# Sample-token logits layout in the stick-breaking layer, and the queue and timing of the gMLP value read-back

A Trainium2 kernel in Tile, reviewed for correctness before it was run.

## The reference

~~~python
import jax, jax.numpy as jnp
from jax import lax
import numpy as np
D_MODEL = 2048
BATCH = 1
SEQ = 256
DEPTH = 2
DEC_BATCH = 1
DEC_SEQ = 32
PAST_LEN = 128
CHUNK = 64
N_MIXERS = 2
N_A_LAYERS = (DEPTH + 1) // 2
N_B_LAYERS = DEPTH // 2
EXPAND = 2
GM_WIDTH = EXPAND * D_MODEL
GM_BLOCK = 128
GM_GROUPS = 16
GM_GROUP_DIM = GM_WIDTH // GM_GROUPS
SB_HEADS = 16
SB_HEAD_DIM = D_MODEL // SB_HEADS
SB_WIDTH = SB_HEADS * SB_HEAD_DIM
SB_Q_BLOCK = 128
NORM_EPS = 1e-6
LN_EPS = 1e-5
kernel_name = "stickbreak_gmlp_hybrid_stream_step"
def rms_norm(x, g):
    xf = x.astype(jnp.float32)
    y = xf * lax.rsqrt(jnp.mean(xf * xf, axis=-1, keepdims=True) + NORM_EPS)
    return (y * g.astype(jnp.float32)).astype(x.dtype)
def layer_norm(x, g, b):
    xf = x.astype(jnp.float32)
    mu = jnp.mean(xf, axis=-1, keepdims=True)
    xc = xf - mu
    var = jnp.mean(xc * xc, axis=-1, keepdims=True)
    y = xc * lax.rsqrt(var + LN_EPS) * g.astype(jnp.float32) + b.astype(jnp.float32)
    return y.astype(x.dtype)
def chunk_causal_mask(n):
    pos = jnp.arange(n)
    return (pos[None, :] // CHUNK) <= (pos[:, None] // CHUNK)
def gmlp_branch(h, w_in, ln_g, ln_b, w_s, b_s, w_out):
    bsz, seq_len, _ = h.shape
    blk = min(seq_len, GM_BLOCK)
    n_blk = seq_len // blk
    proj = jnp.einsum('bld,de->ble', h, w_in)
    u, v, z = jnp.split(proj, 3, axis=-1)
    u = jax.nn.gelu(u)
    v = layer_norm(jax.nn.gelu(v), ln_g, ln_b)
    w = w_s[:, :blk, :blk] * chunk_causal_mask(blk).astype(w_s.dtype)
    vb = v.reshape(bsz, n_blk, blk, GM_GROUPS, GM_GROUP_DIM)
    mixed = jnp.einsum('gts,bnsgc->bntgc', w, vb) + b_s[:, :blk].T[None, None, :, :, None]
    s = u * mixed.reshape(bsz, seq_len, GM_WIDTH)
    y = s * jax.nn.silu(z)
    return jnp.einsum('ble,ed->bld', y, w_out), v
def stick_breaking_attend(q, k, v, q_offset):
    tq = q.shape[1]
    scale = SB_HEAD_DIM ** -0.5
    outs = []
    for start in range(0, tq, SB_Q_BLOCK):
        stop = min(start + SB_Q_BLOCK, tq)
        n_keys = q_offset + stop
        qb = q[:, start:stop].astype(jnp.float32)
        kb = k[:, :n_keys].astype(jnp.float32)
        vb = v[:, :n_keys].astype(jnp.float32)
        logits = jnp.einsum('bqhd,bkhd->bhqk', qb, kb) * scale
        t_pos = q_offset + jnp.arange(start, stop)
        s_pos = jnp.arange(n_keys)
        strict = s_pos[None, :] < t_pos[:, None]
        log_fail = jnp.where(strict, jax.nn.log_sigmoid(-logits), 0.0)
        later_fail = lax.cumsum(log_fail, axis=3, reverse=True) - log_fail
        weights = jnp.where(strict, jnp.exp(jax.nn.log_sigmoid(logits) + later_fail), 0.0)
        outs.append(jnp.einsum('bhqk,bkhd->bqhd', weights, vb))
    return jnp.concatenate(outs, axis=1).astype(v.dtype)
def sb_branch(h, w_in, w_out, cache_k, cache_v):
    bsz, seq_len, _ = h.shape
    proj = jnp.einsum('bld,de->ble', h, w_in)
    q, k, v, z = jnp.split(proj, 4, axis=-1)
    q = q.reshape(bsz, seq_len, SB_HEADS, SB_HEAD_DIM)
    k = k.reshape(bsz, seq_len, SB_HEADS, SB_HEAD_DIM)
    v = v.reshape(bsz, seq_len, SB_HEADS, SB_HEAD_DIM)
    if cache_k is None:
        o = stick_breaking_attend(q, k, v, 0)
    else:
        k_all = jnp.concatenate([cache_k.astype(k.dtype), k], axis=1)
        v_all = jnp.concatenate([cache_v.astype(v.dtype), v], axis=1)
        o = stick_breaking_attend(q, k_all, v_all, cache_k.shape[1])
    y = o.reshape(bsz, seq_len, SB_WIDTH) * jax.nn.silu(z)
    return jnp.einsum('ble,ed->bld', y, w_out), k, v
def setup_inputs(seed: int = 0) -> dict:
    key = jax.random.key(seed)
    ks = jax.random.split(key, 16)
    f32 = jnp.float32
    x_prompt = jax.random.normal(ks[0], (BATCH, SEQ, D_MODEL), f32)
    x_sample = jax.random.normal(ks[1], (DEC_BATCH, DEC_SEQ, D_MODEL), f32)
    cache_sb_k = jax.random.normal(ks[2], (N_B_LAYERS, DEC_BATCH, PAST_LEN, SB_HEADS, SB_HEAD_DIM), f32)
    cache_sb_v = jax.random.normal(ks[3], (N_B_LAYERS, DEC_BATCH, PAST_LEN, SB_HEADS, SB_HEAD_DIM), f32)
    norm_g = 1.0 + 0.02 * jax.random.normal(ks[4], (DEPTH, D_MODEL), f32)
    final_norm_g = 1.0 + 0.02 * jax.random.normal(ks[5], (D_MODEL,), f32)
    gm_w_in = jax.random.normal(ks[6], (N_A_LAYERS, D_MODEL, 3 * GM_WIDTH), f32) * D_MODEL ** -0.5
    gm_ln_g = 1.0 + 0.02 * jax.random.normal(ks[7], (N_A_LAYERS, GM_WIDTH), f32)
    gm_ln_b = 0.02 * jax.random.normal(ks[8], (N_A_LAYERS, GM_WIDTH), f32)
    gm_w_s = jax.random.normal(ks[9], (N_A_LAYERS, GM_GROUPS, GM_BLOCK, GM_BLOCK), f32) * GM_BLOCK ** -0.5
    gm_b_s = 1.0 + 0.02 * jax.random.normal(ks[10], (N_A_LAYERS, GM_GROUPS, GM_BLOCK), f32)
    gm_w_out = jax.random.normal(ks[11], (N_A_LAYERS, GM_WIDTH, D_MODEL), f32) * GM_WIDTH ** -0.5
    sb_w_in = jax.random.normal(ks[12], (N_B_LAYERS, D_MODEL, 4 * SB_WIDTH), f32) * D_MODEL ** -0.5
    sb_w_out = jax.random.normal(ks[13], (N_B_LAYERS, SB_WIDTH, D_MODEL), f32) * SB_WIDTH ** -0.5
    return {"x_prompt": x_prompt, "x_sample": x_sample, "cache_sb_k": cache_sb_k, "cache_sb_v": cache_sb_v,
            "norm_g": norm_g, "final_norm_g": final_norm_g,
            "gm_w_in": gm_w_in, "gm_ln_g": gm_ln_g, "gm_ln_b": gm_ln_b, "gm_w_s": gm_w_s, "gm_b_s": gm_b_s,
            "gm_w_out": gm_w_out, "sb_w_in": sb_w_in, "sb_w_out": sb_w_out}
def reference(x_prompt, x_sample, cache_sb_k, cache_sb_v, norm_g, final_norm_g,
              gm_w_in, gm_ln_g, gm_ln_b, gm_w_s, gm_b_s, gm_w_out, sb_w_in, sb_w_out):
    xp, xs = x_prompt, x_sample
    gm_v_rows = []
    kp_rows, vp_rows, ks_rows, vs_rows = [], [], [], []
    for i in range(DEPTH):
        hp = rms_norm(xp, norm_g[i])
        hs = rms_norm(xs, norm_g[i])
        j = i // N_MIXERS
        if i % N_MIXERS == 0:
            dp, _ = gmlp_branch(hp, gm_w_in[j], gm_ln_g[j], gm_ln_b[j], gm_w_s[j], gm_b_s[j], gm_w_out[j])
            ds, v_new = gmlp_branch(hs, gm_w_in[j], gm_ln_g[j], gm_ln_b[j], gm_w_s[j], gm_b_s[j], gm_w_out[j])
            gm_v_rows.append(v_new)
        else:
            dp, kp, vp = sb_branch(hp, sb_w_in[j], sb_w_out[j], None, None)
            ds, kn, vn = sb_branch(hs, sb_w_in[j], sb_w_out[j], cache_sb_k[j], cache_sb_v[j])
            kp_rows.append(kp)
            vp_rows.append(vp)
            ks_rows.append(kn)
            vs_rows.append(vn)
        xp = xp + dp
        xs = xs + ds
    y_prompt = rms_norm(xp, final_norm_g)
    y_sample = rms_norm(xs, final_norm_g)
    k_prompt_new = jnp.stack(kp_rows)
    v_prompt_new = jnp.stack(vp_rows)
    k_sample_new = jnp.stack(ks_rows)
    v_sample_new = jnp.stack(vs_rows)
    gm_v_sample = jnp.stack(gm_v_rows)
    return (y_prompt, y_sample, k_prompt_new, v_prompt_new, k_sample_new, v_sample_new, gm_v_sample)
_first_inputs = setup_inputs
def setup_inputs(seed=0):
    import zlib
    import numpy as np
    out = dict(_first_inputs(seed))
    spreads = {}
    factors = {}
    for name, (base, spread) in spreads.items():
        noise = np.random.default_rng([zlib.crc32(name.encode()), seed]).standard_normal(out[name].shape)
        drawn = base * np.exp(spread * noise) if base else spread * noise
        out[name] = __import__('jax').numpy.asarray(drawn.astype(out[name].dtype))
    for name, factor in factors.items():
        out[name] = (out[name] * factor).astype(out[name].dtype)
    return out
_narrow_inputs = setup_inputs
def setup_inputs(seed=0):
    out = dict(_narrow_inputs(seed))
    wider = {'final_norm_g': 3.08, 'gm_ln_g': 3.18, 'gm_ln_b': 3.19, 'gm_b_s': 8.16}
    for name, times in wider.items():
        mean = out[name].mean()
        out[name] = (mean + times * (out[name] - mean)).astype(out[name].dtype)
    return out
_drawn_inputs = setup_inputs
def setup_inputs(seed=0):
    import zlib
    import numpy as np
    out = dict(_drawn_inputs(seed))
    spreads = {}
    factors = {}
    for name, (base, spread) in spreads.items():
        noise = np.random.default_rng([zlib.crc32(name.encode()), seed]).standard_normal(out[name].shape)
        drawn = base * np.exp(spread * noise) if base else spread * noise
        out[name] = __import__('jax').numpy.asarray(drawn.astype(out[name].dtype))
    for name, factor in factors.items():
        out[name] = (out[name] * factor).astype(out[name].dtype)
    return out
~~~

## The kernel before

This version passed the check below.

~~~python
from contextlib import ExitStack
import concourse.bass as bass
import concourse.tile as tile
from concourse import mybir
from concourse._compat import with_exitstack
F32 = mybir.dt.float32
F32R = mybir.dt.float32r
AF = mybir.ActivationFunctionType
ALU = mybir.AluOpType
P = 128
D = 2048
T = 288
TP = 256
TS = 32
GW = 4096
NG = 16
NH = 16
PAST = 128
KD = D // P
HK = 8
NORM_EPS = 1e-6
LN_EPS = 1e-5
SCALE = float(P) ** -0.5
LG = 448
LA = 256
LB = 288
LC = 416
NEG = -1e30
XW = 3 * P + T + 1
LN_EXP = "natural_log_exp_and_others"
@with_exitstack
def encoder(ctx, tc, first, xT, gcols, win1, wout1, win2, wout2, lngb, ws, bs, cache, yT, kT_o, vT_o, gmv_o):
    nc = tc.nc
    PS = bass.MemoryType.PSUM
    const = ctx.enter_context(tc.tile_pool(name="const", bufs=1))
    hp = ctx.enter_context(tc.tile_pool(name="hp", bufs=KD))
    vp = ctx.enter_context(tc.tile_pool(name="vp", bufs=NG))
    wr = ctx.enter_context(tc.tile_pool(name="wr", bufs=4))
    wsp = ctx.enter_context(tc.tile_pool(name="wsp", bufs=6))
    ps_acc = ctx.enter_context(tc.tile_pool(name="ps_acc", bufs=3, space=PS))
    ps_t = ctx.enter_context(tc.tile_pool(name="ps_t", bufs=2, space=PS))
    ps_l = ctx.enter_context(tc.tile_pool(name="ps_l", bufs=2, space=PS))
    ps_o = ctx.enter_context(tc.tile_pool(name="ps_o", bufs=1, space=PS))
    V, A, G, PE, SP = nc.vector, nc.scalar, nc.gpsimd, nc.tensor, nc.sync
    halves = []
    def queue(ap, n=2):
        for i in range(n):
            halves.append(ap[:, i * HK * P:(i + 1) * HK * P])
    NCT = GW // P
    for c in range(NCT):
        queue(win1[NCT + c])
    for part in range(2):
        for c in range(16 * part, 16 * part + 16):
            queue(win1[c])
            queue(win1[2 * NCT + c])
        for m in range(KD):
            queue(wout1[part, m])
    order2 = []
    for h in range(NH):
        order2 += [("k", h), ("q", h), ("v", h)]
        if h:
            order2.append(("z", h - 1))
    order2.append(("z", NH - 1))
    col2 = {"q": 0, "k": NH, "v": 2 * NH, "z": 3 * NH}
    for nm, h in order2:
        queue(win2[col2[nm] + h])
    for m in range(KD):
        queue(wout2[m])
    raws, parts = {}, {}
    nxt = {"load": 0, "split": 0, "mm": 0}
    LOAD_AHEAD, SPLIT_AHEAD = 7, 4
    def load_to(j):
        while nxt["load"] <= min(j, len(halves) - 1):
            i = nxt["load"]
            t = wr.tile([P, HK * P], F32, tag="raw", name="raw")
            SP.dma_start(out=t, in_=halves[i])
            raws[i] = t
            nxt["load"] += 1
    def split_to(j):
        while nxt["split"] <= min(j, len(halves) - 1):
            i = nxt["split"]
            load_to(i)
            raw = raws.pop(i)
            hi = wsp.tile([P, HK, P], F32R, tag="whi", name="whi")
            lo = wsp.tile([P, HK, P], F32R, tag="wlo", name="wlo")
            r3 = raw.rearrange("p (k c) -> p k c", k=HK)
            A.activation(out=hi, in_=r3, func=AF.Copy)
            V.tensor_tensor(out=lo, in0=r3, in1=hi.bitcast(F32), op=ALU.subtract)
            parts[i] = (hi, lo)
            nxt["split"] += 1
    events = {}
    step = [0]
    def at(s, when, fn):
        events.setdefault((s, when), []).append(fn)
    def fire(when):
        for fn in events.pop((step[0], when), []):
            fn()
    def products(ps, rhs, k, w, kk, first, last):
        hi, lo = w
        x = rhs[k]
        PE.matmul(ps, hi[:, kk, :], x[:, 0, :], start=first, stop=False)
        PE.matmul(ps, hi[:, kk, :], x[:, 1, :], start=False, stop=False)
        PE.matmul(ps, lo[:, kk, :], x[:, 0, :], start=False, stop=last)
    six = [True]
    def bank():
        i = step[0] % 6 if six[0] else 0
        if i < 3:
            return ps_acc.tile([P, T], F32, tag="acc", name="acc")
        if i < 5:
            return ps_l.tile([P, T], F32, tag="lg", name="accl")
        return ps_o.tile([P, T], F32, tag="o", name="acco")
    def project(rhs, nhalf=2, defer=False):
        fire("pre")
        ps = bank()
        n = nhalf * HK
        rest = None
        for b in range(nhalf):
            j = nxt["mm"]
            load_to(j + LOAD_AHEAD)
            split_to(j + SPLIT_AHEAD - (1 if defer else 0))
            w = parts.pop(j)
            for kk in range(HK):
                k = b * HK + kk
                if defer and k == n - 1:
                    def rest(w=w, k=k, kk=kk):
                        products(ps, rhs, k, w, kk, False, True)
                    continue
                products(ps, rhs, k, w, kk, k == 0, k == n - 1)
            nxt["mm"] += 1
        fire("post")
        step[0] += 1
        return ps, rest
    def rsqrt(out, v, tmp, src, scale, bias, bias_col):
        A.activation(out=tmp, in_=src, func=AF.Ln, scale=scale, bias=bias_col)
        V.tensor_scalar(out=v, in0=src, scalar1=scale, scalar2=bias, op0=ALU.mult, op1=ALU.add)
        A.activation(out=out, in_=tmp, func=AF.Exp, scale=-0.5)
        V.scalar_tensor_tensor(out=tmp, in0=out, scalar=-0.5, in1=out, op0=ALU.mult, op1=ALU.mult)
        V.tensor_tensor(out=tmp, in0=tmp, in1=v, op=ALU.mult)
        V.scalar_tensor_tensor(out=out, in0=tmp, scalar=1.5, in1=out, op0=ALU.add, op1=ALU.mult)
    def token_rstd(ps, pool, tags=("rv", "rt")):
        v = pool.tile([P, T], F32, tag=tags[0], name="rv")
        r = const.tile([P, T], F32, tag="rstd", name="rstd")
        t = pool.tile([P, T], F32, tag=tags[1], name="rt")
        rsqrt(r, v, t, ps, 1.0 / D, NORM_EPS, eps[:, 0:1])
        return r
    def token_sums(parts):
        ps = ps_t.tile([P, T], F32, tag="t", name="ss")
        for i, a in enumerate(parts):
            PE.matmul(ps, ones, a, start=i == 0, stop=i == len(parts) - 1)
        return ps
    with tc.manual_schedule():
        g_sb = const.tile([P, 3 * KD], F32, tag="gcols", name="g_sb")
        ones = const.tile([P, P], F32, tag="ones", name="ones")
        G.memset(ones, 1.0)
        eps = const.tile([P, 2], F32, tag="eps", name="eps")
        G.memset(eps[:, 0:1], NORM_EPS)
        G.memset(eps[:, 1:2], LN_EPS)
        def split_act(dst, src, scale):
            A.activation(out=dst[:, 0, :], in_=src, func=AF.Copy, scale=scale)
            V.scalar_tensor_tensor(
                out=dst[:, 1, :], in0=src, scalar=scale, in1=dst[:, 0, :].bitcast(F32),
                op0=ALU.mult, op1=ALU.subtract,
            )
        def split_plain(dst, src):
            A.activation(out=dst[:, 0, :], in_=src, func=AF.Copy)
            V.tensor_tensor(out=dst[:, 1, :], in0=src, in1=dst[:, 0, :].bitcast(F32), op=ALU.subtract)
        h = {}
        x1 = {}
        rstd = [None]
        with ExitStack() as l1:
            yp = l1.enter_context(tc.tile_pool(name="yp", bufs=16))
            tp = l1.enter_context(tc.tile_pool(name="tp", bufs=2))
            t1 = l1.enter_context(tc.tile_pool(name="t1", bufs=1))
            xw = []
            for k in range(KD):
                t = vp.tile([P, XW], F32, tag="v", name="xw")
                SP.dma_start(out=t, in_=first[k])
                xw.append(t)
            xs = [t[:, 3 * P:3 * P + T] for t in xw]
            SP.dma_start(out=g_sb, in_=gcols)
            warm = ps_t.tile([P, P], F32, tag="t", name="warm")
            for _ in range(10):
                PE.matmul(warm, ones, ones, start=True, stop=True)
            nxt["load"] = nxt["split"] = nxt["mm"] = 6
            load_to(9)
            ps3 = []
            for m in range(3):
                ps3.append(bank())
                step[0] += 1
            w3 = [(wsp.tile([P, HK, P], F32R, tag="whi", name="whi"),
                   wsp.tile([P, HK, P], F32R, tag="wlo", name="wlo")) for _ in range(6)]
            def w_split(k):
                r3 = xw[k][:, 0:3 * P].rearrange("p (m c) -> p m c", m=3)
                m = 0
                while m < 3:
                    i, j = divmod(3 * k + m, HK)
                    n = min(3 - m, HK - j)
                    hi, lo = (t[:, j:j + n, :] for t in w3[i])
                    yield r3[:, m:m + n, :], hi, lo
                    m += n
            for k in range(KD):
                h[k] = hp.tile([P, 2, T], F32R, tag="h", name="h")
                g = xw[k][:, 3 * P + T:XW]
                A.activation(out=h[k][:, 0, :], in_=xs[k], func=AF.Copy, scale=g)
                for src, hi, lo in w_split(k):
                    A.activation(out=hi, in_=src, func=AF.Copy)
                V.scalar_tensor_tensor(
                    out=h[k][:, 1, :], in0=xs[k], scalar=g, in1=h[k][:, 0, :].bitcast(F32),
                    op0=ALU.mult, op1=ALU.subtract,
                )
                for src, hi, lo in w_split(k):
                    V.tensor_tensor(out=lo, in0=src, in1=hi.bitcast(F32), op=ALU.subtract)
                for m in range(3):
                    i, j = divmod(3 * k + m, HK)
                    products(ps3[m], h, k, w3[i], j, k == 0, k == KD - 1)
            split_to(8)
            acc = const.tile([P, T], F32, tag="acc", name="acc1")
            sq = []
            def squares(qs):
                for q in qs:
                    s = yp.tile([P, 2, T], F32, tag="y", name="sq")
                    s2 = yp.tile([P, 2, T], F32, tag="y", name="sq2")
                    for k in range(4):
                        A.activation(out=(s, s2)[k // 2][:, k % 2, :], in_=xs[4 * q + k], func=AF.Square)
                    V.tensor_tensor(out=s, in0=s, in1=s2, op=ALU.add)
                    sq.append(s)
            def squares_end():
                squares((2, 3))
                V.tensor_tensor(out=sq[0], in0=sq[0], in1=sq[1], op=ALU.add)
                V.tensor_tensor(out=sq[2], in0=sq[2], in1=sq[3], op=ALU.add)
                V.tensor_tensor(out=sq[0], in0=sq[0], in1=sq[2], op=ALU.add)
                V.tensor_tensor(out=acc, in0=sq[0][:, 0, :], in1=sq[0][:, 1, :], op=ALU.add)
            at(3, "pre", lambda: squares((0, 1)))
            at(4, "pre", squares_end)
            def first_rstd():
                A.preload_act_table_set(LN_EXP)
                rstd[0] = token_rstd(token_sums([acc]), t1)
            at(4, "post", first_rstd)
            vg, zt = {}, {}
            stats = t1.tile([P, 3, NG, 6], F32, tag="stats", name="stats")
            def v_tile(c, ps, s):
                def evac():
                    t = tp.tile([P, T], F32, tag="vt", name="vt")
                    V.tensor_tensor(out=t, in0=ps, in1=rstd[0], op=ALU.mult)
                    A.activation(out=t, in_=t, func=AF.Gelu_apprx_tanh)
                    st["v"] = t
                g, half = divmod(c, 2)
                def turn():
                    if half == 0:
                        zt[g] = yp.tile([P, 9, 32, 2], F32, tag="y", name="zb")
                    V.transpose(out=zt[g][:, :, :, half], in_=st["v"].rearrange("p (j a) -> p j a", a=32))
                    if half == 0:
                        return
                    z = zt.pop(g)
                    st["d"] = d = tc.dram_tile([T, 2 * P], F32, name="vd")
                    for q in range(4):
                        G.dma_start(
                            out=d[:, 64 * q:64 * q + 64].rearrange("(j a) e -> a j e", a=32),
                            in_=z[32 * q:32 * q + 32].rearrange("a j b m -> a j (b m)"),
                        )
                def back():
                    d = st["d"]
                    t = vp.tile([P, 3, 2 * P], F32, tag="v", name="vg")
                    G.dma_start(out=t[:, 0:2, :], in_=d[0:TP, :].rearrange("(k p) e -> p k e", p=P))
                    for m in range(4):
                        G.dma_start(out=t[32 * m:32 * m + 32, 2, :], in_=d[TP:T, :])
                    vg[g] = t
                def keep():
                    for b in range(3):
                        V.bn_stats(out=stats[:, b, g, :], in_=vg[g][:, b, :])
                    if c == NCT - 1:
                        ln_stats()
                st = {}
                e = max(s + 1, 6 + s // 2)
                at(e, "pre", evac)
                at(e, "post", turn)
                if half:
                    at(e + (c < NCT - 1), "post", back)
                    at(min(e + 5, NCT + 4), "pre", keep)
            mv = t1.tile([P, 3, 2], F32, tag="mv", name="mv")
            lr = t1.tile([P, 3], F32, tag="lr", name="lr")
            def ln_stats():
                A.preload_act_table_set(LN_EXP)
                for b in range(3):
                    V.bn_aggr(out=mv[:, b, :], in_=stats[:, b, :, :])
                var = t1.tile([P, 3], F32, tag="lv", name="lv")
                tmp = t1.tile([P, 3], F32, tag="lt", name="lt")
                rsqrt(lr, var, tmp, mv[:, :, 1], 1.0, LN_EPS, eps[:, 1:2])
            grp, wd, vd4 = {}, {}, {}
            def group_loads(g):
                early = g in (2, 3)
                if early:
                    e = yp.tile([P, 3, P], F32, tag="y", name="early")
                w = e[:, 0, :] if early else tp.tile([P, P], F32, tag="ws", name="ws")
                G.memset(w[64:128, 0:64], 0.0)
                G.dma_start(out=w[0:64, :], in_=ws[g, 0:64, :])
                G.dma_start(out=w[64:128, 64:P], in_=ws[g, 64:128, 64:P])
                if g % 2 == 0:
                    d = e[:, 1, :] if early else tp.tile([P, P], F32, tag="wd", name="wd", bufs=1)
                    G.memset(d, 0.0)
                    for m in range(4):
                        G.dma_start(out=d[32 * m:32 * m + 32, 32 * m:32 * m + 32], in_=ws[g + m // 2, 0:32, 0:32])
                    wd[g // 2] = d
                b = e[:, 2, :] if early else tp.tile([P, P], F32, tag="bs", name="bs")
                G.dma_start(out=b, in_=bs[g:g + 1, :].to_broadcast([P, P]))
                pool, tag = (yp, "y") if early else (tp, "gb")
                gb = pool.tile([P, 2, 2 * P], F32, tag=tag, name="gb")
                G.dma_start(out=gb, in_=lngb[g:g + 1, :, :].to_broadcast([P, 2, 2 * P]))
                grp[g] = (w, b, gb)
            for g, n in enumerate((15, 17, 21, 23)):
                at(n, "pre", lambda g=g: group_loads(g))
            for c in range(NCT):
                ps = ps3[c] if c < 3 else project(h)[0]
                v_tile(c, ps, c)
            def group_norm(g):
                w, b, gb = grp[g]
                t = vg[g]
                for i in range(3):
                    V.tensor_scalar(
                        out=t[:, i, :], in0=t[:, i, :], scalar1=mv[:, i, 0:1], scalar2=lr[:, i:i + 1],
                        op0=ALU.subtract, op1=ALU.mult,
                    )
                V.tensor_tensor(out=t, in0=t, in1=gb[:, 0:1, :].to_broadcast([P, 3, 2 * P]), op=ALU.mult)
                V.tensor_tensor(out=t, in0=t, in1=gb[:, 1:2, :].to_broadcast([P, 3, 2 * P]), op=ALU.add)
                G.dma_start(out=gmv_o[:, g * 2 * P:(g + 1) * 2 * P], in_=t[0:32, 2, :])
                if g % 2 == 0:
                    vd4[g // 2] = tp.tile([P, P], F32, tag="vd4", name="vd4", bufs=1)
                for m in (2 * (g % 2), 2 * (g % 2) + 1):
                    r = slice(32 * m, 32 * m + 32)
                    G.tensor_copy(out=vd4[g // 2][r], in_=t[r, 2, :].rearrange("p (c m) -> p m c", m=2)[:, m % 2])
            y = {}
            mts = {}
            def m_of(g):
                if g not in mts:
                    mts[g] = tp.tile([P, 2, T], F32, tag="mt", name="mt")
                return mts[g]
            def group_mix(g, mx):
                st = {}
                def mix():
                    pm = ps_t.tile([P, 2, TP], F32, tag="t", name="pm")
                    w = grp[g][0]
                    v = vg[g].rearrange("p k (c m) -> p k m c", m=2)
                    for half in range(2):
                        for k in range(2):
                            PE.matmul(
                                pm[:, half, k * P:(k + 1) * P], v[:, k, half], w,
                                start=half == k == 0, stop=True, skip_group_check=True,
                            )
                    st["pm"] = pm
                def bias():
                    V.tensor_tensor(
                        out=m_of(g)[:, :, 0:TP].rearrange("p h (k t) -> p h k t", k=2),
                        in0=st["pm"].rearrange("p h (k t) -> p h k t", k=2),
                        in1=grp[g][1].unsqueeze(1).unsqueeze(1).to_broadcast([P, 2, 2, P]), op=ALU.add,
                    )
                at(mx, "post", mix)
                at(mx + 1, "pre", bias)
            def sample_mix(i, mx):
                st = {}
                def mix():
                    pm = ps_t.tile([P, 4, 32], F32, tag="t", name="pms")
                    PE.matmul(pm, vd4[i], wd[i], start=True, stop=True)
                    st["pm"] = pm
                def bias():
                    for h in range(2):
                        V.tensor_tensor(
                            out=m_of(2 * i + h)[:, :, TP:T], in0=st["pm"][:, 2 * h:2 * h + 2, :],
                            in1=grp[2 * i + h][1][:, 0:TS].unsqueeze(1).to_broadcast([P, 2, TS]), op=ALU.add,
                        )
                at(mx, "post", mix)
                at(mx + 1, "pre", bias)
            def c_tile(c, s):
                g, half = divmod(c, 2)
                mx = mix_step(g)
                st = {}
                if half == 0:
                    group_mix(g, mx)
                    if g % 2 == 0:
                        sample_mix(g // 2, mx + (2 if g else 1))
                    n = g + 4 if g < 2 else g + 2
                    if 6 <= n < NG or g < 2:
                        at(mx + 1, "pre", lambda: group_loads(n))
                def u_evac():
                    u = tp.tile([P, T], F32, tag="vt", name="ut")
                    V.tensor_tensor(out=u, in0=st["u"], in1=rstd[0], op=ALU.mult)
                    A.activation(out=u, in_=u, func=AF.Gelu_apprx_tanh)
                    st["g"] = u
                at(s + 1, "pre", u_evac)
                def z_evac():
                    pool, tag = (yp, "y") if c == 1 else (tp, "zt")
                    z = pool.tile([P, T], F32, tag=tag, name="zt")
                    V.tensor_tensor(out=z, in0=st["z"], in1=rstd[0], op=ALU.mult)
                    th = t1.tile([P, T], F32, tag="rv", name="th")
                    A.activation(out=th, in_=z, func=AF.Tanh, scale=0.5)
                    V.scalar_tensor_tensor(out=z, in0=th, scalar=1.0, in1=z, op0=ALU.add, op1=ALU.mult)
                    V.scalar_tensor_tensor(out=z, in0=z, scalar=0.5, in1=st["g"], op0=ALU.mult, op1=ALU.mult)
                    st["s"] = z
                at(s + 2, "pre", z_evac)
                def finish():
                    m = mts[g][:, half, :]
                    V.tensor_tensor(out=m, in0=m, in1=st["s"], op=ALU.mult)
                    t = yp.tile([P, 2, T], F32R, tag="y", name="y")
                    split_plain(t, m)
                    y[c] = t
                    if half:
                        mts.pop(g)
                at(s0 + 8 + g if g < 2 else max(s + 2, group_base(g) + 3) if g % 2 == 0 else s + 2, "pre", finish)
                return st
            acc2 = const.tile([P, T], F32, tag="acc", name="acc2")
            def out_tile(part, m, ps):
                if part == 0:
                    xr = tp.tile([P, T], F32, tag="zt", name="xr")
                    G.dma_start(out=xr, in_=xT[:, m, :])
                def evac():
                    if part == 0:
                        if m % 2 == 0:
                            x1[m // 2] = vp.tile([P, 2, T], F32, tag="v", name="x1")
                        x = x1[m // 2][:, m % 2, :]
                        V.tensor_tensor(out=x, in0=ps, in1=xr, op=ALU.add)
                        return
                    x = x1[m // 2][:, m % 2, :]
                    V.tensor_tensor(out=x, in0=ps, in1=x, op=ALU.add)
                    h2[m] = hp.tile([P, 2, T], F32R, tag="h", name="h2")
                    split_act(h2[m], x, g_sb[:, KD + m:KD + m + 1])
                    s = vp.tile([P, T], F32, tag="v", name="sq")
                    A.activation(out=s, in_=x, func=AF.Square)
                    if m == 0:
                        V.tensor_copy(out=acc2, in_=s)
                    else:
                        V.tensor_tensor(out=acc2, in0=acc2, in1=s, op=ALU.add)
                return evac
            h2 = {}
            s0 = step[0]
            def group_base(g):
                return s0 + 4 * g + KD * (g // 8)
            def mix_step(g):
                return max(group_base(g), s0 + 6 + (g == 1))
            for g in range(NG):
                at(max(group_base(g - g % 2) - 2 + g % 2, s0 + (5, 6, 7, 9)[min(g, 3)]), "pre", lambda g=g: group_norm(g))
            for part in range(2):
                for c in range(16 * part, 16 * part + 16):
                    st = c_tile(c, step[0])
                    st["u"], _ = project(h)
                    st["z"], _ = project(h)
                yy = [None] * 16
                class Late:
                    def __getitem__(self, k, part=part):
                        return y[16 * part + k]
                rest = []
                for m in range(KD):
                    ps, r = project(Late(), defer=m < 2)
                    at(step[0] if m else step[0] + 1, "pre", out_tile(part, m, ps))
                    if r:
                        rest.append(r)
                    if m == 1:
                        for r in rest:
                            r()
        with ExitStack() as l2:
            yq = l2.enter_context(tc.tile_pool(name="yq", bufs=10))
            tq = l2.enter_context(tc.tile_pool(name="tq", bufs=2))
            tr = l2.enter_context(tc.tile_pool(name="tr", bufs=1))
            six[0] = False
            def second_rstd():
                A.preload_act_table_set(LN_EXP)
                rstd[0] = token_rstd(token_sums([acc2]), tr, ("za", "os"))
            at(step[0], "post", second_rstd)
            mask = tr.tile([P, LG], F32, tag="mask", name="mask")
            G.memset(mask, 1.0)
            for a, n, base in ((0, P, 0), (LB, P, 0), (LC, TS, 96)):
                G.affine_select(
                    out=mask[:, a:a + n], in_=mask[:, a:a + n], compare_op=ALU.is_gt, fill=0.0,
                    base=base, pattern=[[1, n]], channel_multiplier=-1,
                )
            G.affine_select(
                out=mask[:, LC:LG], in_=mask[:, LC:LG], compare_op=ALU.is_ge, fill=0.0,
                base=-96, pattern=[[0, TS]], channel_multiplier=1,
            )
            nmask = tr.tile([P, LG], F32, tag="nmask", name="nmask")
            V.tensor_scalar(out=nmask, in0=mask, scalar1=-1.0, scalar2=-NEG, op0=ALU.add, op1=ALU.mult)
            tri_f = tr.tile([P, 2, P], F32, tag="wq", name="trif")
            G.memset(tri_f, -1.0)
            G.affine_select(
                out=tri_f[:, 0, :], in_=tri_f[:, 0, :], compare_op=ALU.is_ge, fill=0.0,
                base=0, pattern=[[-1, P]], channel_multiplier=1,
            )
            tri = tr.tile([P, 2, P], F32R, tag="tri", name="tri")
            V.tensor_copy(out=tri, in_=tri_f)
            y2 = {}
            hd = {}
            first_of = [0] * 4 + [4] * 4 + [8] * 4 + [12] * 3 + [15]
            sg = {}
            def group_of(i):
                f = first_of[i]
                return sg.setdefault(f, {}), i - f, i == NH - 1 or first_of[i + 1] != f
            def shared(i, what):
                gr, m, _ = group_of(i)
                if what not in gr:
                    gr[what] = tr.tile([P, P], F32, tag=what + "4", name=what + "4")
                    if what == "w":
                        V.memset(gr[what], 0.0)
                return gr[what], slice(32 * m, 32 * m + 32)
            def head_loads(i):
                t = tq.tile([P, 2, P], F32, tag="cache", name="cache")
                G.dma_start(out=t, in_=cache[i])
                hd[i] = {"cache": t}
            def parts_of(src, n, tag):
                t = tr.tile([P, 2, n], F32R, tag=tag, name=tag)
                split_plain(t, src)
                return t
            def three(out, a, b):
                PE.matmul(out, a[:, 0, :], b[:, 0, :], start=True, stop=False, skip_group_check=True)
                PE.matmul(out, a[:, 0, :], b[:, 1, :], start=False, stop=False, skip_group_check=True)
                PE.matmul(out, a[:, 1, :], b[:, 0, :], start=False, stop=True, skip_group_check=True)
            def scaled(ps, tag, extra=None):
                t = tq.tile([P, T], F32, tag=tag, name=tag)
                if extra is None:
                    V.tensor_tensor(out=t, in0=ps, in1=rstd[0], op=ALU.mult)
                else:
                    V.scalar_tensor_tensor(out=t, in0=ps, scalar=extra, in1=rstd[0], op0=ALU.mult, op1=ALU.mult)
                return t
            def v_head(i, ps, s):
                def evac():
                    t = scaled(ps, "vT")
                    G.dma_start(out=vT_o[i], in_=t)
                    z = tr.tile([P, 9, 32], F32, tag="vz", name="vz")
                    V.transpose(out=z, in_=t.rearrange("p (j a) -> p j a", a=32))
                    d = tc.dram_tile([T, P], F32, name="vd2")
                    for q in range(4):
                        G.dma_start(
                            out=d[:, 32 * q:32 * q + 32].rearrange("(j a) e -> a j e", a=32),
                            in_=z[32 * q:32 * q + 32],
                        )
                    vt = tq.tile([P, 2, P], F32, tag="vtok", name="vtok")
                    G.dma_start(out=vt, in_=d[0:TP, :].rearrange("(k p) e -> p k e", p=P))
                    v4, r = shared(i, "v")
                    G.dma_start(out=v4[r, :], in_=d[TP:T, :])
                    hd[i]["v"] = vt
                def keep():
                    hd[i]["vs"] = parts_of(hd[i]["v"][:, 0, :], P, "vs")
                at(s + 1, "pre", evac)
                at(s + 3, "pre", keep)
            def k_head(i, ps, s):
                def evac():
                    t = scaled(ps, "kT")
                    G.dma_start(out=kT_o[i], in_=t)
                    hd[i]["k"] = t
                    hd[i]["ks"] = parts_of(t[:, 0:P], P, "ks")
                at(s + 1, "pre", evac)
            def q_head(i, ps, s):
                def evac():
                    t = scaled(ps, "qT", SCALE)
                    hd[i]["q"] = t
                    hd[i]["qs"] = parts_of(t[:, 0:TP], TP, "qs")
                at(s + 1, "pre", evac)
                def logits():
                    q, k = hd[i]["q"], hd[i]["k"]
                    lg = ps_l.tile([P, LG], F32, tag="lg", name="lg")
                    three(lg[:, 0:LA], hd[i]["ks"], hd[i]["qs"])
                    PE.matmul(lg[:, LA:LB], hd[i]["cache"][:, 0, :], q[:, TP:T], start=False, stop=True, skip_group_check=True)
                    PE.matmul(lg[:, LC:LG], k[:, 160:T], q[:, TP:T], start=False, stop=True, skip_group_check=True)
                    PE.matmul(lg[:, LB:LC], k[:, P:TP], q[:, P:TP], start=False, stop=True, skip_group_check=True)
                    hd[i]["lg"] = lg
                at(s + 1, "post", logits)
                def fails():
                    lg = hd[i]["lg"]
                    a = vp.tile([P, LG], F32, tag="v", name="la")
                    A.activation(out=a, in_=lg, func=AF.Abs)
                    A.activation(out=a, in_=a, func=AF.Exp, scale=-1.0)
                    A.activation(out=a, in_=a, func=AF.Ln, bias=1.0)
                    V.scalar_tensor_tensor(out=a, in0=lg, scalar=0.0, in1=a, op0=ALU.max, op1=ALU.add)
                    V.tensor_tensor(out=a, in0=a, in1=mask, op=ALU.mult)
                    sp = tr.tile([P, 2, LG], F32R, tag="sp", name="sp")
                    split_plain(sp, a)
                    hd[i]["sp"] = sp
                at(s + 2, "pre", fails)
                def cumsum():
                    lg, sp = hd[i]["lg"], hd[i]["sp"]
                    for j in range(2):
                        PE.matmul(lg, tri[:, 0, :], sp[:, j, :], start=False, stop=True, skip_group_check=True)
                    for j in range(2):
                        PE.matmul(lg[:, P:LB], tri[:, 1, :], sp[:, j, LB:LG], start=False, stop=True, skip_group_check=True)
                at(s + 3, "post", cumsum)
                def weights():
                    w = vp.tile([P, LG], F32, tag="v", name="w")
                    V.scalar_tensor_tensor(out=w, in0=hd[i]["lg"], scalar=0.0, in1=nmask, op0=ALU.min, op1=ALU.add)
                    A.activation(out=w, in_=w, func=AF.Exp)
                    hd[i]["w"] = w
                    hd[i]["ws"] = parts_of(w[:, 0:LA], LA, "wq")
                    w4, r = shared(i, "w")
                    V.tensor_copy(out=w4[r, r], in_=w[96:128, LC:LG])
                at(s + 4, "pre", weights)
                def values():
                    w, v = hd[i]["w"], hd[i]["v"]
                    o = ps_o.tile([P, TP], F32, tag="o", name="o")
                    three(o, hd[i]["vs"], hd[i]["ws"])
                    PE.matmul(o[:, P:TP], v[:, 1, :], w[:, LB:LC], start=False, stop=True, skip_group_check=True)
                    hd[i]["o"] = o
                    gr, m, end = group_of(i)
                    if m == 0:
                        gr["o"] = ps_t.tile([P, 4, TS], F32, tag="t", name="os")
                    PE.matmul(
                        gr["o"][:, m, :], hd[i]["cache"][:, 1, :], w[:, LA:LB], start=m == 0, stop=True, skip_group_check=True,
                    )
                    if end:
                        n = 32 * (m + 1)
                        PE.matmul(
                            gr["o"][:, 0:m + 1, :], gr["v"][0:n, :], gr["w"][0:n, 0:n],
                            start=False, stop=True, skip_group_check=True,
                        )
                at(s + 4, "post", values)
            def z_head(i, ps, s):
                def evac():
                    z = scaled(ps, "zT")
                    a = tr.tile([P, T], F32, tag="za", name="za")
                    A.activation(out=a, in_=z, func=AF.Abs)
                    A.activation(out=a, in_=a, func=AF.Exp, scale=-1.0)
                    A.activation(out=a, in_=a, func=AF.Ln, bias=1.0)
                    V.scalar_tensor_tensor(out=a, in0=z, scalar=0.0, in1=a, op0=ALU.min, op1=ALU.subtract)
                    A.activation(out=a, in_=a, func=AF.Exp)
                    V.tensor_tensor(out=z[:, 0:TP], in0=z[:, 0:TP], in1=a[:, 0:TP], op=ALU.mult)
                    z4, r = shared(i, "z")
                    V.tensor_tensor(out=z4[:, r], in0=z[:, TP:T], in1=a[:, TP:T], op=ALU.mult)
                    hd[i]["z"] = z
                at(s + 1, "pre", evac)
                def finish():
                    o = tr.tile([P, TP], F32, tag="os", name="os")
                    V.tensor_tensor(out=o, in0=hd[i]["o"], in1=hd[i]["z"][:, 0:TP], op=ALU.mult)
                    pool, tag = (hp, "h") if i == NH - 1 else (yq, "yq") if i % 3 else (vp, "v")
                    t = pool.tile([P, 2, T], F32R, tag=tag, name="y2")
                    split_plain(t[:, :, 0:TP], o)
                    y2[i] = t
                    hd.pop(i)
                    gr, m, end = group_of(i)
                    if end:
                        o = tr.tile([P, 4, TS], F32, tag="o4", name="o4")
                        z = gr["z"].rearrange("p (m t) -> p m t", m=4)
                        V.tensor_tensor(out=o[:, 0:m + 1], in0=gr["o"][:, 0:m + 1], in1=z[:, 0:m + 1], op=ALU.mult)
                        for j in range(m + 1):
                            split_plain(y2[i - m + j][:, :, TP:T], o[:, j, :])
                        sg.pop(first_of[i])
                at(max(s + 1, qstep[i] + 5), "pre", finish)
            qstep = {}
            head_loads(0)
            for nm, i in order2:
                ps, _ = project(h2)
                s = step[0] - 1
                if nm == "k":
                    if i + 1 < NH:
                        head_loads(i + 1)
                    k_head(i, ps, s)
                elif nm == "v":
                    v_head(i, ps, s)
                elif nm == "q":
                    qstep[i] = s
                    q_head(i, ps, s)
                else:
                    z_head(i, ps, s)
            acc3 = const.tile([P, T], F32, tag="acc", name="acc3")
            last = [acc3]
            def last_tile(m, ps):
                def evac():
                    x = x1[m // 2][:, m % 2, :]
                    V.tensor_tensor(out=x, in0=ps, in1=x, op=ALU.add)
                    s = tr.tile([P, T], F32, tag="os", name="sq3")
                    A.activation(out=s, in_=x, func=AF.Square)
                    if m == 0:
                        V.tensor_copy(out=acc3, in_=s)
                    elif m == KD - 1:
                        last.append(s)
                    else:
                        V.tensor_tensor(out=acc3, in0=acc3, in1=s, op=ALU.add)
                    A.activation(out=x, in_=x, func=AF.Copy, scale=g_sb[:, 2 * KD + m:2 * KD + m + 1])
                return evac
            rest = []
            for m in range(KD):
                ps, r = project(y2, defer=m < 2)
                at(step[0] if m else step[0] + 1, "pre", last_tile(m, ps))
                if r:
                    rest.append(r)
                if m == 1:
                    for r in rest:
                        r()
            fire("pre")
            r3 = token_rstd(token_sums(last), tr, ("za", "os"))
            for a, n in [(0, 1), (1, 1)] + [(m, 2) for m in range(2, KD, 2)]:
                x = x1[a // 2][:, a % 2:a % 2 + n, :]
                V.tensor_tensor(out=x, in0=x, in1=r3.unsqueeze(1).to_broadcast([P, n, T]), op=ALU.mult)
                SP.dma_start(out=yT[:, a:a + n, :], in_=x)
    assert not events, sorted(events)
def kernel(x_prompt, x_sample, cache_sb_k, cache_sb_v, norm_g, final_norm_g,
           gm_w_in, gm_ln_g, gm_ln_b, gm_w_s, gm_b_s, gm_w_out, sb_w_in, sb_w_out):
    import numpy as np
    import concourse.bacc as bacc
    from concourse.bass_utils import run_bass_kernel_spmd
    a = np.asarray
    def cols(w, n):
        k = w.shape[0] // P
        return np.ascontiguousarray(a(w).reshape(k, P, n, P).transpose(2, 1, 0, 3).reshape(n, P, k * P))
    def gains(v):
        return a(v).reshape(KD, P).T
    def groups(v):
        return a(v)[0].reshape(NG, 2, 4, 32).transpose(0, 2, 3, 1).reshape(NG, 2 * P)
    x = np.concatenate([a(x_prompt)[0], a(x_sample)[0]], axis=0)
    wo1 = a(gm_w_out)[0]
    bsr = a(gm_b_s)[0]
    win1 = cols(a(gm_w_in)[0], 3 * GW // P)
    g1 = a(norm_g[0]).reshape(KD, P, 1)
    w3 = win1[GW // P:GW // P + 3].reshape(3, P, KD, P).transpose(2, 1, 0, 3).reshape(KD, P, 3 * P)
    arrays = {
        "first": np.ascontiguousarray(np.concatenate([w3, x.T.reshape(KD, P, T), g1], axis=2)),
        "xT": np.ascontiguousarray(x.T.reshape(KD, P, T).transpose(1, 0, 2)),
        "gcols": np.ascontiguousarray(np.concatenate(
            [gains(norm_g[0]), gains(norm_g[1]), gains(final_norm_g)], axis=1)),
        "win1": win1,
        "wout1": np.stack([cols(wo1[:GW // 2], KD), cols(wo1[GW // 2:], KD)]),
        "win2": cols(a(sb_w_in)[0], 4 * NH),
        "wout2": cols(a(sb_w_out)[0], KD),
        "lngb": np.ascontiguousarray(np.stack(
            [groups(gm_ln_g), groups(gm_ln_b)], axis=1)),
        "ws": np.ascontiguousarray(a(gm_w_s)[0].transpose(0, 2, 1)),
        "bs": np.ascontiguousarray(bsr),
        "cache": np.ascontiguousarray(np.stack(
            [a(cache_sb_k)[0, 0].transpose(1, 2, 0), a(cache_sb_v)[0, 0].transpose(1, 0, 2)], axis=2)),
    }
    nc = bacc.Bacc("TRN2", target_bir_lowering=False, num_devices=1)
    ins = {n: nc.dram_tensor(f"in_{n}", v.shape, F32, kind="ExternalInput").ap() for n, v in arrays.items()}
    shapes = {"yT": (P, KD, T), "kT_o": (NH, P, T), "vT_o": (NH, P, T), "gmv_o": (TS, GW)}
    outs = {n: nc.dram_tensor(f"out_{n}", s, F32, kind="ExternalOutput").ap() for n, s in shapes.items()}
    with tile.TileContext(nc) as tc:
        encoder(tc, **ins, **outs)
    r = run_bass_kernel_spmd(nc, [{f"in_{n}": v for n, v in arrays.items()}], core_ids=[0])
    got = {n: a(r.results[0][f"out_{n}"]) for n in shapes}
    y = got["yT"].transpose(2, 1, 0).reshape(T, D)
    k = got["kT_o"].transpose(2, 0, 1)
    v = got["vT_o"].transpose(2, 0, 1)
    c = np.ascontiguousarray
    return (
        c(y[:TP])[None], c(y[TP:])[None],
        c(k[:TP])[None, None], c(v[:TP])[None, None],
        c(k[TP:])[None, None], c(v[TP:])[None, None],
        c(got["gmv_o"].reshape(TS, NG, 4, 32, 2).transpose(0, 1, 4, 2, 3).reshape(TS, GW))[None, None],
    )
~~~

## The change

The gMLP value tiles are read back from their DRAM turn-around buffers on the SP queue instead of the GpSimd queue, one step later, so that the buffer writes and the reads no longer share one issuing engine. In the attention layer the sample block's keys move from partitions 96–127 to 64–95, so its matmul needs only 96 stationary columns. The cache-key matmul is widened with a zero-padded query and writes both sample column blocks of the logits bank. That leaves zeros under the rows the shorter matmul does not reach.

~~~diff
--- before.py
+++ after.py
@@ -260,11 +260,11 @@
                         )
                 def back():
                     d = st["d"]
                     t = vp.tile([P, 3, 2 * P], F32, tag="v", name="vg")
-                    G.dma_start(out=t[:, 0:2, :], in_=d[0:TP, :].rearrange("(k p) e -> p k e", p=P))
+                    SP.dma_start(out=t[:, 0:2, :], in_=d[0:TP, :].rearrange("(k p) e -> p k e", p=P))
                     for m in range(4):
-                        G.dma_start(out=t[32 * m:32 * m + 32, 2, :], in_=d[TP:T, :])
+                        SP.dma_start(out=t[32 * m:32 * m + 32, 2, :], in_=d[TP:T, :])
                     vg[g] = t
                 def keep():
                     for b in range(3):
                         V.bn_stats(out=stats[:, b, g, :], in_=vg[g][:, b, :])
@@ -274,9 +274,9 @@
                 e = max(s + 1, 6 + s // 2)
                 at(e, "pre", evac)
                 at(e, "post", turn)
                 if half:
-                    at(e + (c < NCT - 1), "post", back)
+                    at(e + 1 + (c < NCT - 1), "post", back)
                     at(min(e + 5, NCT + 4), "pre", keep)
             mv = t1.tile([P, 3, 2], F32, tag="mv", name="mv")
             lr = t1.tile([P, 3], F32, tag="lr", name="lr")
             def ln_stats():
@@ -465,16 +465,16 @@
                 rstd[0] = token_rstd(token_sums([acc2]), tr, ("za", "os"))
             at(step[0], "post", second_rstd)
             mask = tr.tile([P, LG], F32, tag="mask", name="mask")
             G.memset(mask, 1.0)
-            for a, n, base in ((0, P, 0), (LB, P, 0), (LC, TS, 96)):
+            for a, n, base in ((0, P, 0), (LB, P, 0), (LC, TS, 64)):
                 G.affine_select(
                     out=mask[:, a:a + n], in_=mask[:, a:a + n], compare_op=ALU.is_gt, fill=0.0,
                     base=base, pattern=[[1, n]], channel_multiplier=-1,
                 )
             G.affine_select(
                 out=mask[:, LC:LG], in_=mask[:, LC:LG], compare_op=ALU.is_ge, fill=0.0,
-                base=-96, pattern=[[0, TS]], channel_multiplier=1,
+                base=-64, pattern=[[0, TS]], channel_multiplier=1,
             )
             nmask = tr.tile([P, LG], F32, tag="nmask", name="nmask")
             V.tensor_scalar(out=nmask, in0=mask, scalar1=-1.0, scalar2=-NEG, op0=ALU.add, op1=ALU.mult)
             tri_f = tr.tile([P, 2, P], F32, tag="wq", name="trif")
@@ -510,14 +510,14 @@
             def three(out, a, b):
                 PE.matmul(out, a[:, 0, :], b[:, 0, :], start=True, stop=False, skip_group_check=True)
                 PE.matmul(out, a[:, 0, :], b[:, 1, :], start=False, stop=False, skip_group_check=True)
                 PE.matmul(out, a[:, 1, :], b[:, 0, :], start=False, stop=True, skip_group_check=True)
-            def scaled(ps, tag, extra=None):
-                t = tq.tile([P, T], F32, tag=tag, name=tag)
+            def scaled(ps, tag, extra=None, n=T):
+                t = tq.tile([P, n], F32, tag=tag, name=tag)
                 if extra is None:
                     V.tensor_tensor(out=t, in0=ps, in1=rstd[0], op=ALU.mult)
                 else:
-                    V.scalar_tensor_tensor(out=t, in0=ps, scalar=extra, in1=rstd[0], op0=ALU.mult, op1=ALU.mult)
+                    V.scalar_tensor_tensor(out=t[:, 0:T], in0=ps, scalar=extra, in1=rstd[0], op0=ALU.mult, op1=ALU.mult)
                 return t
             def v_head(i, ps, s):
                 def evac():
                     t = scaled(ps, "vT")
@@ -547,18 +547,20 @@
                     hd[i]["ks"] = parts_of(t[:, 0:P], P, "ks")
                 at(s + 1, "pre", evac)
             def q_head(i, ps, s):
                 def evac():
-                    t = scaled(ps, "qT", SCALE)
+                    t = scaled(ps, "qT", SCALE, T + TS)
+                    V.memset(t[:, T:T + TS], 0.0)
                     hd[i]["q"] = t
                     hd[i]["qs"] = parts_of(t[:, 0:TP], TP, "qs")
                 at(s + 1, "pre", evac)
                 def logits():
                     q, k = hd[i]["q"], hd[i]["k"]
                     lg = ps_l.tile([P, LG], F32, tag="lg", name="lg")
                     three(lg[:, 0:LA], hd[i]["ks"], hd[i]["qs"])
-                    PE.matmul(lg[:, LA:LB], hd[i]["cache"][:, 0, :], q[:, TP:T], start=False, stop=True, skip_group_check=True)
-                    PE.matmul(lg[:, LC:LG], k[:, 160:T], q[:, TP:T], start=False, stop=True, skip_group_check=True)
+                    two = lg[:, LA:LG].rearrange("p (a b) -> p a b", b=TS)[:, 0:6:5, :]
+                    PE.matmul(two, hd[i]["cache"][:, 0, :], q[:, TP:T + TS], start=False, stop=True, skip_group_check=True)
+                    PE.matmul(lg[0:96, LC:LG], k[:, 192:T], q[:, TP:T], start=False, stop=True, skip_group_check=True)
                     PE.matmul(lg[:, LB:LC], k[:, P:TP], q[:, P:TP], start=False, stop=True, skip_group_check=True)
                     hd[i]["lg"] = lg
                 at(s + 1, "post", logits)
                 def fails():
@@ -586,9 +588,9 @@
                     A.activation(out=w, in_=w, func=AF.Exp)
                     hd[i]["w"] = w
                     hd[i]["ws"] = parts_of(w[:, 0:LA], LA, "wq")
                     w4, r = shared(i, "w")
-                    V.tensor_copy(out=w4[r, r], in_=w[96:128, LC:LG])
+                    V.tensor_copy(out=w4[r, r], in_=w[64:96, LC:LG])
                 at(s + 4, "pre", weights)
                 def values():
                     w, v = hd[i]["w"], hd[i]["v"]
                     o = ps_o.tile([P, TP], F32, tag="o", name="o")
~~~

## The check

The check is the build for the chip, then a run in the instruction-level simulator with its race detector on. The run must end, and the outputs must be finite and agree with the reference within bounds. The ways it can end:

A. it passes
B. a data race: two accesses to the same memory (SBUF, PSUM or DRAM) that nothing orders, a PSUM bank conflict among them
C. a semaphore race: a wait that different increments can meet, or an increment or clear that is not ordered with a wait and can change what the wait sees
D. deadlock or hang: instructions wait on each other for ever, whether the build finds the cycle, the simulator stops, or the run times out
E. NaN or inf turns up in an output or on the way
F. wrong values: finite, but they differ from the reference by more than the check allows
G. a read of memory that was never written or still holds another tile's data, or an access out of bounds
H. the build refuses the kernel: no space, an operand or instruction that the hardware rules do not allow, or a check of the builder such as low-precision accumulation
I. the chip stops the program with an error

## The review, before the run

**Logits bank, written bits.** The tile is `[P, 448]` fp32, 1792 bytes, so it fits one bank. `three(lg[:, 0:LA], ...)` opens with `start=True` at M=128, which clears the bits of the whole bank in all four quadrants.

`two` views columns 256..447 as 6 blocks of 32, and `[:, 0:6:5, :]` picks blocks 0 and 5. Those are columns 256..287 (LA:LB) and 416..447 (LC:LG). The moving operand `q[:, TP:T + TS]` has 64 columns against 2×32 outputs. The bits there are clear, so block 0 receives cache·q and block 5 receives exact zeros on all 128 partitions.

Then `lg[0:96, LC:LG]` with `start=False` adds onto zero in quadrants 0–2. Partitions 96–127 keep the zeros. `lg[:, LB:LC]` lands on clear bits and overwrites, because the strided output never addressed those columns. Every byte that `Abs` reads in `fails` has therefore been written. All writers are PE in program order, and the order matters: `two` must precede the 96-row matmul, and it does.

**Builder acceptance of `two`.** A 3-D output against a 2-D moving operand already occurs in `PE.matmul(pm, vd4[i], wd[i], ...)`. The stepped slice is the one new form; its count is ceil(6/5)=2 and its last index, 5, is in range. M=96 starts at partition 0, which is legal.

**Key indexing.** `k[:, 192:T]` is 96 columns, so partition p holds token 192+p and sample key j sits at p=64+j. The first select keeps p < 64+i and the second keeps p ≥ 64, which gives j < i: the strict mask. Partitions 96 and above fail the first select, since 64+31=95. `w[64:96, LC:LG]` reads the same rows, and no use of 96 or 160 remains for this block.

**Cumulative sum.** `tri[:, 0, :]` sums p ≥ i, and keys still ascend with partition. `sp` is masked to zero outside 64..95. The total over `sp[:, j, LB:LG]` is therefore unchanged for the cache columns. Masked rows get -1e30 before Exp and become 0.

**q tile.** `scaled` writes `t[:, 0:T]` and `V.memset(t[:, T:T + TS], 0.0)` fills the other 32 columns before `logits` reads them. The other callers keep n=T. The padding multiplies finite cache values by zero, so no NaN can arise.

**SBUF space.** The long-lived pools take about 154.6 KB per partition (3.0 const, 36.9 hp, 49.2 vp, 16.4 wr, 49.2 wsp). Layer 1 adds 56,832 bytes. Layer 2 rises from 56,192 to 56,448 because qT grows by 2×128 bytes. It stays below the layer 1 peak that already fitted.

**Read-back on SP.** `turn` writes `d` from GpSimd's queue and `back` reads it from SP's. The Trainium skill's DMA page says that a shared queue does not order a read after an earlier write; a completion semaphore does. The dependence through the DRAM tile needed such a wait on the old queue too, and tile tracking emits it whichever engine issues.

`back` fires at post e+2, or at post e+1=33 for c=31. `keep` fires at pre e+5, capped at 36. For c=1 that is 8 then 11; for c=29, 32 then 35; for c=31, 33 then 36. `group_norm(0)` follows at 37. `st["d"]` is local to each `v_tile`.

**Slots and deadlock.** The first vg tile needs an xw slot at step 8, and the last xw reads are the squares at step 4. The order of first writes in tag "v" is unchanged. SP may stall weight loads behind a `vd` wait. That wait rests on transposes and DMAs earlier in program order, whose weights were loaded earlier still. The load of half j+7 reuses the raw slot of j+3, whose split does not depend on that load. No cycle appears.

**Cross-quadrant copy.** The 32-row copy from partition 64 to `w4[r, r]` is the same kind as the old one from 96, with one SBUF input.

**Least trust:** the stepped PSUM view `[:, 0:6:5, :]`, both for builder support and for bit tracking limited to its addressed columns.

Chances: A 88, B 2, C 1, D 2, E 1, F 2, G 1, H 3, I 0.

Forecast: A

## The result

The version passed the check. It also gave the right result on a Trainium2 chip.

## Which parts matter

Each of these was run through the same check:

- the change without its part at lines 264 to 266 (from `G.dma_start(out=t[:, 0:2, :], in_=d[0:TP, :].rearrange("(k p) e -> p k`) of the kernel before: passed the check
- the change without its part at lines 551 to 551 (from `t = scaled(ps, "qT", SCALE)`) of the kernel before: was refused by the build ("IndexError: slice (Some(256), Some(320), None) for dimension 1 is out of range [0, 288] for [128, 288] /   line 646, in encoder: ps, _ = project(h2) /   line 130, in project: fire("post")")
- the change without its part at lines 559 to 590 (from `PE.matmul(lg[:, LA:LB], hd[i]["cache"][:, 0, :], q[:, TP:T], start=Fal`) of the kernel before: gave wrong values ("output 0 (1, 256, 2048): relative error 1.229e-06 (under 2e-2 is asked for); farthest at (0, 120, 1664): 4.0596699714660645 for 4.059662818908691 / output 1 (1, 32, 2048): relative error 3.386e-01 (under 2e-2 is asked for); farthest at (0, 26, 985): 1.7725951671600342 for 0.252042680978775 / output 2 (1, 1, 256, 16, 128): relative error 6.270e-07 (under 2e-2 is asked for); farthest at (0, 0, 174, 14, 126): 1.4675880670547485 for 1.4675918817520142")

## Why

**Mask and data move together.** With `k[:, 192:T]`, partition p of the sample block holds token 192+p, so sample key j sits at p = 64+j. The selects with base 64 and base -64 keep 64 ≤ p < 64+i, which is j < i. `w[64:96, LC:LG]` takes the same rows for the value product.

The run without the part at lines 559 to 590 had the moved mask with the old matmuls and the old copy. There the sample keys stand at partitions 96 to 127, all masked off, and rows 64 to 95 hold prompt tokens 224 to 255. The prompt output kept a relative error of 1.229e-06 and the sample output reached 3.386e-01. That is what this reading predicts.

**Every byte that `fails` reads is written.** `three(lg[:, 0:LA], ...)` opens the bank with `start=True` at 128 output partitions. `fails` then reads all 448 columns with `Abs`, but the new sample matmul reaches only `lg[0:96, LC:LG]`. Partitions 96 to 127 of those columns are covered by the second block of `two`, columns 416 to 447. That block is the product of cache keys with the 32 zero columns of the query, so it is exact zero. Without it, `fails` would read PSUM that this tile never wrote (not run).

The later matmuls all carry `start=False`, so they add where a bit is set and overwrite where it is clear. The two contributions to LC:LG therefore give the logits in rows 0 to 95 and zeros below, in either order. A `start=True` on one of the three matmuls that follow `three` in `logits` would clear bits that the others had set. The `cumsum` matmuls would then overwrite logits instead of adding to them (not run).

**The query is wide enough and fully written.** `q[:, TP:T + TS]` needs 320 columns. `scaled(ps, "qT", SCALE, T + TS)` allocates them, the scaling writes 0 to 287, and `V.memset(t[:, T:T + TS], 0.0)` writes the rest. The run that kept the 288-column tile was refused: "slice (Some(256), Some(320), None) for dimension 1 is out of range [0, 288]". Dropping only the memset would have the matmul read SBUF that this tile never wrote (not run).

**The read-back does not depend on its queue.** `turn` writes `d` from GpSimd, and `back` reads it from SP. The Trainium skill's DMA page says that a shared queue does not order a read after an earlier write; a completion semaphore does. The code has no explicit wait, so the ordering comes from the tracked dependence on the DRAM tile. The run with the reads left on GpSimd also passed, so that part is not needed for correctness.

The step counts also fit. For c = 31, e is 32, so `back` fires at post 33 and `keep` at pre 36. A `back` delayed to post 36 would leave `vg[15]` missing when `keep` asks for it (not run).

**Not settled.** No run isolates the one-step delay of `back`, the mask bases alone, or the order of the two sample matmuls. No timing is shown, so nothing says whether the change is faster.

## On a chip

A simulator pass alone leaves open whether silicon sets written-bits for a stepped output as modelled. The Trainium skill's PSUM page reports, as measured on trn2, that a strided output sets bits only on the columns it addresses, and the chip run shown gave the right result. Nothing shown tells how many chip runs or inputs that covers.

## The review in hindsight

The forecast was right. The deciding step was to follow columns 416 to 447 quadrant by quadrant: zeros from `two` on all 128 partitions, then 96 rows added, so partitions 96 to 127 are written before `fails` reads them. Matching mask, key slice and weight copy to rows 64 to 95 closed the other main risk. The run with lines 559 to 590 left out confirms that the mask must agree with the other two.

One statement is wrong: "the order matters: `two` must precede the 96-row matmul, and it does." With `start=False` on both, the reverse order gives the same values. The 96-row product would overwrite clear columns in quadrants 0 to 2. `two` would then add zero there and overwrite quadrant 3 with zero. What must come first is the `start=True` in `three`. The slip did not affect the forecast.

The place named as least trusted, the stepped view `[:, 0:6:5, :]`, was accepted by the build and ran correctly.

## What to carry to other kernels

When a block of rows moves to other partitions, list every user of the old position (operand slice, mask, copy out) and check that all moved together; here a mix of old and new gave finite but wrong sample outputs. When a matmul is narrowed, find what writes the rows it no longer reaches before a full-height read. When an operand slice grows, check the tile's allocated width and who writes the added columns. A DMA read moved to another queue needs its completion wait, but so did the read on the old queue.
